# A change to a kernel

A Trainium2 kernel in raw Bass. Each change is traced through the code before it is run; then its result is given, and at the end why.

## The inputs

From the reference program:

~~~python
D_MODEL = 1024
BATCH = 1
SEQ = 128
DEPTH = 2
DEC_BATCH = 1
DEC_SEQ = 128
PAST_LEN = 128
GRID_W = 64
NORM_EPS = 1e-6
MLA_HEADS = 4
MLA_NOPE = 128
MLA_ROPE = 64
MLA_V = 128
Q_LORA = 384
KV_LORA = 256
ROPE_BASE = 10000.0
MLA_SCALE = (MLA_NOPE + MLA_ROPE) ** -0.5
Q_BLOCK = 128
GDN_HEADS = 4
GDN_DK = 64
GDN_DV = 64
GDN_CONV = 3
GDN_CHUNK = 64
RWKV_HEADS = 4
RWKV_N = 64
RWKV_W_LORA = 64
RWKV_A_LORA = 64
RWKV_G_LORA = 128
RWKV_GN_EPS = 64e-5
N_EXPERTS = 64
TOP_K = 8
N_GROUPS = 8
TOPK_GROUPS = 4
D_EXPERT = 256
D_SHARED = 256
ROUTE_SCALE = 2.5
MOE_BLOCK = 128
MLA_W = MLA_HEADS * MLA_V
GDN_QK = GDN_HEADS * GDN_DK
GDN_W = GDN_HEADS * GDN_DV
RWKV_W = RWKV_HEADS * RWKV_N
MIX_W = MLA_W + GDN_W + RWKV_W
GDN_CONV_CH = 2 * GDN_QK + GDN_W
P_MLA = Q_LORA + KV_LORA + MLA_ROPE
P_GDN = GDN_CONV_CH + GDN_W + 4 * GDN_HEADS
P_RWKV = 3 * RWKV_W + 2 * RWKV_W_LORA + 2 * RWKV_A_LORA + RWKV_G_LORA
P_IN = P_MLA + P_GDN + P_RWKV
~~~

The reference program's inputs, by name, type and shape:

~~~text
x_prompt: float32 [1, 128, 1024]
x_sample: float32 [1, 128, 1024]
cache_mla_ckv: float32 [1, 2, 128, 256]
cache_mla_kpe: float32 [1, 2, 128, 64]
state_gdn: float32 [1, 2, 2, 4, 64, 64]
state_rwkv: float32 [1, 2, 2, 4, 64, 64]
c: float32 [1, 1024]
c_ctx: float32 [1024]
ada_w: float32 [2, 1024, 6144]
ada_b: float32 [2, 6144]
norm1: float32 [2, 1024]
w_in: float32 [2, 1024, 2896]
mla_q_norm: float32 [2, 384]
mla_w_uq: float32 [2, 384, 768]
mla_kv_norm: float32 [2, 256]
mla_w_ukv: float32 [2, 256, 1024]
gdn_conv: float32 [2, 3, 768]
gdn_a_log: float32 [2, 2, 4]
gdn_dt_bias: float32 [2, 2, 4]
gdn_norm: float32 [2, 64]
rwkv_mu_prev: float32 [2, 1152]
rwkv_mu_next: float32 [2, 1152]
rwkv_w0: float32 [2, 2, 256]
rwkv_w2: float32 [2, 2, 64, 256]
rwkv_a0: float32 [2, 2, 256]
rwkv_a2: float32 [2, 2, 64, 256]
rwkv_g2: float32 [2, 128, 256]
rwkv_k_k: float32 [2, 256]
rwkv_k_a: float32 [2, 256]
rwkv_r_k: float32 [2, 4, 64]
rwkv_gn_w: float32 [2, 256]
rwkv_gn_b: float32 [2, 256]
w_out: float32 [2, 1024, 1024]
norm2: float32 [2, 1024]
moe_router: float32 [2, 1024, 64]
moe_bias: float32 [2, 64]
moe_w_gu: float32 [2, 64, 1024, 512]
moe_w_down: float32 [2, 64, 256, 1024]
shared_w_gu: float32 [2, 1024, 512]
shared_w_down: float32 [2, 256, 1024]
norm_f: float32 [1024]
~~~

## The kernel

This version passes the check below. Parts that the changes do not touch are left out, as marked.

~~~python
from contextlib import ExitStack
import numpy as np
import concourse.bass as bass
from concourse import mybir
F32 = mybir.dt.float32
I32 = mybir.dt.int32
BF16 = mybir.dt.bfloat16
U32 = mybir.dt.uint32
ALU = mybir.AluOpType
ACT = mybir.ActivationFunctionType
AX = mybir.AxisListType.X
T = 128
D = 1024
KD = D // 128
LAYERS = 2
EPS = 1e-6
HEADS = 4
NOPE, ROPE, VDIM = 128, 64, 128
QL, KVL = 384, 256
MLA_SCALE = (NOPE + ROPE) ** -0.5
GRID_W = 64
ROPE_BASE = 10000.0
N = 64
GN_EPS = 64e-5
P_MLA = QL + KVL + ROPE
Z_G = P_MLA
Z_GATE = Z_G + 3 * HEADS * N
Z_AB = Z_GATE + HEADS * N
Z_R = Z_AB + 4 * HEADS
Z_K, Z_V = Z_R + 256, Z_R + 512
Z_WD, Z_AD, Z_GD = Z_R + 768, Z_R + 896, Z_R + 1024
P_IN = Z_R + 1152
ZC = 6
# ... lines 34 to 47 left out
CONV = 384
SHIFTED = [Z_G + CONV * c for c in range(2)] + [Z_R + CONV * c for c in range(3)]
# ... lines 50 to 76 left out
    c["far"] = -BIG * (p == f)
    c["eye"] = p % 64 == np.arange(64)[None, :]
    return np.concatenate([np.asarray(c[n], np.float32).reshape(T, -1) for n in CONSTS], 1)
# ... lines 80 to 87 stand in the diff
    both = [(g, b) for g in range(2) for b in range(2)]
    t = [(("T1", kind, g, b), "A") for g, b in both]
    for k in range(1, LEVELS):
# ... lines 91 to 98 left out
def plan(l):
# ... lines 100 to 103 left out
    for c in range(ZC):
        t += [(("z", c, g), "A") for g in range(2)]
        t += [(("modT",) + turning, "V")] if turning else []
        turning = None
        for la, j, q in chunk_parts(l, c):
# ... lines 109 to 120 stand in the diff
        t += [(("gate",) + GATES[i], "A"), (("mla", g, h), "V")]
    t += [(("qkT", g, s), "A") for g in range(2) for s in range(2)]
    t += [(("row", g, d), "A") for g in range(2) for d in range(2)]
# ... lines 124 to 143 left out
class Tiles:
    def __init__(self):
        self.order, self.index, self.who, self.rank, self.start, self.used = [], [], [], [], [], []
# ... lines 147 to 163 left out
    def filled(self, l, name):
        return self.start[l] + self.index[l][name] + 1
    def emptied(self, l, name):
        return self.rank[l][name]
# ... lines 168 to 200 left out
def build(nc, a, consts, outs):
    tiles = Tiles()
    y_prompt, y_sample, new_ckv, new_kpe, new_gdn, new_rwkv = outs
    with ExitStack() as ctx:
        def sb(name, n, parts=128):
            return ctx.enter_context(nc.sbuf_tensor(name, [parts, n], F32))
        def sem(name):
            return ctx.enter_context(nc.semaphore(name))
        ring = [sb(f"ring{s}", 4096) for s in range(SLOTS)]
        W1 = sb("W1", 8192)
        PR = sb("PR", 7168)
        C = sb("consts", CW)
        X = sb("x", 2 * D)
        HT = sb("hT", KD * 2 * T)
# ... lines 215 to 217 left out
        SM = sb("small", 1730)
        most = ctx.enter_context(nc.sbuf_tensor("more_blocks", [128, 1 + 2 * MORE], I32))
        P = ctx.enter_context(nc.psum_tensor("P", [128, 8, 512], F32))
        def cst(name, parts=128):
            o, w = CONSTS[name]
            return C[0:parts, o:o + w]
# ... lines 224 to 229 left out
        def v3(ap, k):
            return ap.rearrange("p (k n) -> p k n", k=k)
        ident = cst("ident")
# ... lines 233 to 237 left out
        small = {}
# ... lines 239 to 250 left out
        sm = {}
# ... lines 252 to 258 left out
        modT = sm["modT"].rearrange("p (l m k g) -> p l m k g", l=LAYERS, m=6, k=KD)
# ... lines 260 to 263 left out
        gg = sm["gg"].rearrange("p (d g h) -> p d g h", d=2, g=2)
        beta = sm["beta"].rearrange("p (d g h) -> p d g h", d=2, g=2)
        gc = sm["gcs"][:, 0:16].rearrange("p (d g h) -> p d g h", d=2, g=2)
        ngc = sm["ngc"].rearrange("p (d g h) -> p d g h", d=2, g=2)
        egc = sm["egs"][:, 0:16].rearrange("p (d g h) -> p d g h", d=2, g=2)
# ... lines 269 to 275 stand in the diff
                        ("qpe", 512), ("kT", 1536), ("v", 1536)]:
            mla[name] = W1[:, o:o + w]
            o += w
        cqn, ckvn, kpe = v3(mla["cqn"], 2), v3(mla["ckvn"], 3), v3(mla["kpe"], 3)
        cqT, ckvT = v3(mla["cqT"], 3), v3(mla["ckvT"], 2)
        kpeT = mla["kpeT"][0:64, :]
        qpe, kT, vv = v3(mla["qpe"], 2), v3(mla["kT"], HEADS), v3(mla["v"], 3)
# ... lines 283 to 286 left out
        qT = HT[:, 0:1024].rearrange("p (h g t) -> p h g t", h=HEADS, g=2)
# ... lines 288 to 308 left out
        nat = []
# ... lines 310 to 320 left out
        wdT = [v3(nat[g]["wdT"][0:64, :], 4) for g in range(2)]
# ... lines 322 to 361 left out
        const_in = sem("const_in")
# ... lines 363 to 368 left out
        filled = sem("tile_filled")
        empty = {"V": sem("tile_emptied_v"), "A": sem("tile_emptied_a")}
        x_done = sem("x_done")
        cT_ready = sem("cT_ready")
        small_in = sem("small_in")
        adab_in = sem("adab_in")
        mix_in = sem("mix_in")
        ctx_in = sem("ctx_in")
# ... lines 377 to 381 left out
        xn_ready = sem("xn_ready")
        mod_ready = sem("modulation_ready")
# ... lines 384 to 390 stand in the diff
        gates_a = sem("gates_a")
        cq_ready = sem("cq_ready")
        ckv_ready = sem("ckv_ready")
# ... lines 394 to 411 left out
        ckv_out = sem("ckv_stored")
# ... lines 413 to 428 left out
        xT = {"A": sem("xT_ready_a"), "V": sem("xT_ready_v")}
# ... lines 430 to 450 left out
        def _(sp):
# ... lines 452 to 462 left out
            for l in range(LAYERS):
                def piece(i, k, n, src):
# ... lines 465 to 468 left out
                    elif held:
                        sp.wait_ge(filled, tiles.filled(l, last_tile(held)))
# ... lines 471 to 477 left out
                for i, (what, _) in enumerate(PIECES[l]):
                    if what[0] == "ada":
                        la, j, q = what[1:]
                        piece(i, 2, 2048, pairs(a["ada_w"][la:la + 1, :, 2048 * j:2048 * j + 2048])[:, 2 * q:2 * q + 2, :])
                        if l == 0 and i == SLOTS - 1:
                            sp.dma_start(C[:, 128:], consts[:, 128:]).then_inc(const_in, 16)
# ... lines 484 to 507 left out
                def main_pair(p, u, first):
                    for i in range(2):
                        s = 2 * u + i
                        if first:
                            if s < 3:
                                sp.wait_ge(filled, tiles.filled(l, last_tile([w for w, t in PIECES[l] if t == s][-1])))
# ... lines 514 to 574 left out
            sp.wait_ge(ckv_out, 32 * LAYERS)
            sp.wait_ge(state_out, 32 * LAYERS)
        @block.tensor
        def _(pe):
            def tile(l, name):
                settled[0] = False
                i = tiles.index[l][name]
                assert i == order[0], name
                order[0] += 1
                if i >= 8:
                    need(l, tiles.order[l][i - 8])
                return P[:, i % 8, :]
            def need(l, name):
                pe.wait_ge(empty[tiles.who[l][name]], tiles.emptied(l, name))
# ... lines 589 to 593 left out
            def mm(out, lhsT, rhs, start, stop):
                return pe.matmul(out, lhsT, rhs, start=start, stop=stop)
            order, settled = [0], [False]
            cT = v3(sm["cT"], KD)
            for l in range(LAYERS):
# ... lines 599 to 605 left out
                def ada_part(la, j, q):
                    k_tile = tiles.index[l][("ada", la, j)]
                    if q == 0 and k_tile >= 8:
                        need(l, tiles.order[l][k_tile - 8])
                    w = v3(piece(("ada", la, j, q))[:, :], 2)
                    b = tile(l, ("ada", la, j)) if q == 3 else P[:, k_tile % 8, :]
                    pe.nop().then_inc(narrow_turns, 1)
                    for k in range(2):
                        for t in range(4):
                            last = pe.matmul(b[32 * t:32 * t + 32, :], cT[:, 2 * q + k, :],
                                             w[:, k, 512 * t:512 * t + 512], start=q == 0 and k == 0,
                                             stop=q == 3 and k == 1, skip_group_check=True)
                    last.then_inc(filled if q == 3 else ada_used, 1)
                    pe.nop().then_inc(narrow_turns, 1)
                def turn_ada(la, j):
                    b = tile(l, ("modT", la, j))
                    need(l, ("ada", la, j))
                    for k in range(4):
                        last = pe.transpose(b[:, 128 * k:128 * k + 128], stage.rearrange("r (p k) -> r k p", k=4)[:, k, :],
                                            ident)
                    last.then_inc(filled, 1)
# ... lines 627 to 638 left out
                def to_columns(which, xn_count):
                    for g in range(2):
                        for n in range(2):
                            b = tile(l, (which, g, n))
                            if n == 0:
                                pe.wait_ge(xn_ready, l * 4 + (xn_count + g))
                            for k in range(4):
                                src = (xs1 if which == "h1" else xs)[:, g, 512 * n:512 * n + 512]
# ... lines 647 to 653 stand in the diff
                for c in range(ZC):
                    w = v3(piece(("w_in", c))[:, 0:KD * ZW[c]], KD)
                    for g in range(2):
# ... lines 657 to 660 left out
                    if turning:
                        turn_ada(*turning)
                    turning = None
                    for la, j, q in chunk_parts(l, c):
# ... lines 665 to 687 stand in the diff
                    for k in range(3):
                        last = pe.transpose(b[:, 128 * k:128 * k + 128], cqn[:, g, 128 * k:128 * k + 128], ident)
                    last.then_inc(filled, 1)
                for blk in range(3):
                    b = tile(l, ("ckvT", blk))
                    pe.wait_ge(ckv_ready, l * 3 + (blk + 1))
# ... lines 694 to 700 stand in the diff
                    b = tile(l, ("qT", hp))
                    for h in (2 * hp, 2 * hp + 1):
                        for k in range(3):
# ... lines 704 to 706 left out
                for g in range(2):
                    b = tile(l, ("qpe", g))
                    for k in range(3):
# ... lines 710 to 715 stand in the diff
                    for h in range(HEADS):
                        last = turn_narrow(b[0:64, 128 * h:128 * h + 128], qpe[:, g, 64 * h:64 * h + 64], ident)
# ... lines 718 to 720 left out
                for h in range(HEADS):
                    b = tile(l, ("kT", h))
# ... lines 723 to 728 stand in the diff
                        w = ukv[:, k, :].rearrange("p (h n) -> p h n", h=HEADS)[:, :, NOPE:NOPE + VDIM]
                        last = mm(b, ckvT[:, k, 128 * blk:128 * blk + 128], w, k == 0, k == 1)
# ... lines 731 to 734 left out
                def score(g, h):
# ... lines 736 to 738 left out
                    mm(b[:, 0:128 * (1 + g)], qpeT[:, g, h, :], kpeT[:, keys], False, True).then_inc(filled, 1)
# ... lines 740 to 759 left out
                def solve(ki):
                    kind = KINDS[ki]
                    def blocks(out, lhsT, rhs):
                        for d in range(2):
                            for h in range(HEADS):
                                c0 = 64 * (4 * d + h)
# ... lines 766 to 807 left out
                    for g in range(2):
                        out = [tile(l, ("V", kind, g, d)) for d in range(2)]
                        need(l, ("U", kind, g, 0))
                        need(l, ("U", kind, g, 1))
                        for h in range(HEADS):
                            for d in range(2):
                                k0, m0 = 64 * d, 64 * (1 - d)
# ... lines 815 to 818 left out
                    for g in range(2):
# ... lines 820 to 822 left out
                        for h in range(HEADS):
                            for d in range(2):
                                m0 = 64 * (1 - d)
# ... lines 826 to 829 left out
                for g in range(2):
                    for s in range(2):
# ... lines 832 to 834 left out
                        for h in range(HEADS):
                            c0 = Z_G + 256 * s + 64 * h
# ... lines 837 to 854 left out
                for name, s in (("kS", 1), ("qS", 0)):
                    b = tile(l, (name, 1))
                    for d in range(2):
                        for h in range(HEADS):
                            c0 = 64 * (4 * d + h)
                            last = mm(b[:, c0:c0 + 64], qkT[1][:, s, h, :], S0g[:, d, h, :], True, True)
# ... lines 861 to 866 stand in the diff
                        c0 = Z_WD + 64 * q
                        last = turn_narrow(b[0:64, 128 * q:128 * q + 128], z[:, g, c0:c0 + 64], ident)
                    last.then_inc(filled, 1)
                    b = tile(l, ("gdT", g))
                    pe.transpose(b[:, 0:128], z[:, g, Z_GD:Z_GD + 128], ident).then_inc(filled, 1)
# ... lines 872 to 879 left out
                for g in range(2):
                    b = tile(l, ("rgate", g))
                    mm(b[:, 0:256], gdT[g], g2, True, True).then_inc(filled, 1)
# ... lines 883 to 892 left out
                b = tile(l, ("S", "gdn"))
                pe.wait_ge(kdec_ready, l + 1)
                for d in range(2):
                    for h in range(HEADS):
                        c0 = 64 * (4 * d + h)
# ... lines 898 to 910 left out
                for g in range(2):
                    pe.wait_ge(rwp, l * 4 + (2 + g + 1))
                    for name, src in (("KTt", Ktl), ("RT", Rt), ("BT", Bh), ("KhT", Kh)):
                        b = tile(l, (name, g))
                        for d in range(2):
                            for q in range(2):
                                c0 = 128 * (2 * d + q)
# ... lines 918 to 989 left out
                b = tile(l, ("S", "rwkv"))
# ... lines 991 to 1187 left out
        def _(act):
            def row(ap, l):
                return ap[l:l + 1, :].partition_broadcast(128)
            def f(l, name):
                act.wait_ge(filled, tiles.filled(l, name))
                return P[:, tiles.bank(l, name), :]
            def done(ins, name):
                assert tiles.rank[now[0]][name] == cnt[0] + 1 and tiles.who[now[0]][name] == "A", name
                cnt[0] += 1
                ins.then_inc(empty["A"], 1)
# ... lines 1198 to 1212 left out
            for l in range(LAYERS):
                now[0] = l
                act.wait_ge(x_done, l + 1)
                def stage_ada(la, j):
                    name = ("ada", la, j)
                    done(act.activation(stage, f(l, name), ACT.Copy), name)
                def norm(which, n):
                    for g in range(2):
                        ins = act.activation(W1[:, 6144:7168] if which == 0 else PR[:, 0:D], x[:, g, :], ACT.Square,
                                             accum_out=sm["ss"][:, g:g + 1])
# ... lines 1223 to 1227 left out
                    act.activation(sm["rs"][:, 2:4], sm["rs"][:, 0:2], ACT.Exp, scale=-0.5).then_inc(rs_ready, 1)
                def columns(which):
                    for h in range(2):
                        name = (f"h{which + 1}", 1, h)
                        b = f(l, name)
                        for k in range(4):
                            kk = 4 * h + k
                            last = act.activation(hT[:, kk, 128:256], b[:, 128 * k:128 * k + 128], ACT.Identity,
                                                  bias=modT[:, l, 3 * which, kk, 1:2],
                                                  scale=modT[:, l, 3 * which + 1, kk, 1:2])
# ... lines 1238 to 1243 left out
                for name in small:
                    act.dma_start(small[name], row(small_src[name], l)).then_inc(small_in, 16)
                conv = a["gdn_conv"]
                for j, (tap, mu) in enumerate(((0, "rwkv_mu_prev"), (2, "rwkv_mu_next"))):
                    act.dma_start(mix3[:, j, 0:768], conv[l:l + 1, tap, :].partition_broadcast(128)
                                  ).then_inc(mix_in, 16)
# ... lines 1250 to 1255 stand in the diff
                        done(act.activation(z[:, g, 512 * c:512 * c + ZW[c]], f(l, name)[:, 0:ZW[c]], ACT.Copy), name)
# ... lines 1257 to 1302 stand in the diff
                for blk in range(3):
                    name = ("ckvT", blk)
# ... lines 1305 to 1314 stand in the diff
                                        ACT.Copy), name)
                for h in range(HEADS):
                    name = ("kT", h)
                    done(act.activation(kT[:, h, :], f(l, name)[:, 0:384], ACT.Copy), name)
                act.wait_ge(filled, tiles.filled(l, ("v", 2)))
# ... lines 1320 to 1325 left out
                act.wait_ge(ckv_out, l * 32 + 32)
                def attend(n):
# ... lines 1328 to 1331 left out
                    ins = act.activation(prob[h % 2][:, 0:128 * nk], f(l, name)[:, 0:128 * nk], ACT.Exp,
                                         bias=sm["mx"][:, h:h + 1], scale=MLA_SCALE, accum_out=sm["sum"][:, h:h + 1])
# ... lines 1334 to 1366 left out
                act.wait_ge(filled, tiles.filled(l, ("mla", 1, 3)))
# ... lines 1368 to 1378 left out
                act.wait_ge(gates_v, l * 4 + 4)
                act.wait_ge(empty["V"], tiles.emptied(l, ("decay",)))
# ... lines 1381 to 1398 left out
                for g in range(2):
                    act.wait_ge(rw_v, l * 6 + (g + 1))
                    act.activation(nat[g]["lw"], nat[g]["lw"], ACT.Sigmoid)
                    act.activation(nat[g]["a"], nat[g]["a"], ACT.Sigmoid).then_inc(rw_a, 1)
# ... lines 1403 to 1412 left out
                def root(pi):
# ... lines 1414 to 1418 left out
                    act.activation(nq, nq, ACT.Exp, scale=-0.5).then_inc(fin_a, 1)
# ... lines 1420 to 1465 left out
                act.wait_ge(empty["V"], tiles.emptied(l, ("out", 1, 1)))
# ... lines 1467 to 1478 left out
                assert cnt[0] == max(r for n, r in tiles.rank[l].items() if tiles.who[l][n] == "A")
# ... lines 1480 to 1496 left out
                def turned(i, n):
                    act.wait_ge(t_full, n + 1)
                    act.activation(ohT[i], v3(P[:, tb, 256:512], 2), ACT.Copy)
                    act.activation(aeT[i], v3(P[:, tb, 0:256], 2), ACT.Copy).then_inc(t_ready, 1)
                def weights(i, n):
                    act.wait_ge(w_full, n + 1)
                    act.activation(slot_w[:, i:i + 1], P[:, gb, 0:1], ACT.Copy).then_inc(w_ready, 1)
                def y_parts(n):
                    act.wait_ge(y_full, n + 1)
                    for h in range(2):
                        act.activation(y_hi[:, h, :], P[:, xy[h], :], ACT.Copy).then_inc(hi_ready, 1)
                    for h in range(2):
                        act.wait_ge(rest_ready, 2 * n + (h + 1))
                        act.activation(y_mid[:, h, :], y_rest[:, h, :], ACT.Copy).then_inc(mid_ready, 1)
# ... lines 1511 to 1562 left out
            act.activation(sm["rs"][:, 2:4], sm["rs"][:, 0:2], ACT.Exp, scale=-0.5).then_inc(rs_ready, 1)
        @block.vector
        def _(dve):
            def f(l, name):
                dve.wait_ge(filled, tiles.filled(l, name))
                return P[:, tiles.bank(l, name), :]
            def done(ins, name):
                assert tiles.rank[now[0]][name] == cnt[0] + 1 and tiles.who[now[0]][name] == "V", name
                cnt[0] += 1
                ins.then_inc(empty["V"], 1)
            def tt(out, p, q, op):
                return dve.tensor_tensor(out, p, q, op)
# ... lines 1575 to 1583 left out
                dve.tensor_scalar(sm["ss"][:, 2:4], sm["ss"][:, 0:2], 1.0 / D, EPS, ALU.mult, ALU.add
                                  ).then_inc(ss_eps, 1)
                dve.wait_ge(rs_ready, n + 1)
            for l in range(LAYERS):
# ... lines 1588 to 1591 left out
                        dve.tensor_scalar((xs, xs1)[which == 0][:, g, :], x[:, g, :], sm["rs"][:, 2 + g:3 + g], None,
                                          ALU.mult).then_inc(xn_ready, 1)
# ... lines 1594 to 1605 left out
                def take_ada(la, j):
                    name = ("modT", la, j)
                    b = f(l, name)
                    groups = b.rearrange("p (k m h c) -> p m h k c", k=4, m=2, h=2)[:, :, :, :, 0:2]
                    for m in range(2):
                        last = tt(modT[:, la, 2 * j + m, :, :].rearrange("p (h k) g -> p h k g", h=2), groups[:, m, :, :, :],
                                  adabT[:, la, 2 * j + m, :].rearrange("p (h k a) -> p h k a", h=2, a=1
                                                                       ).to_broadcast([128, 2, 4, 2]), ALU.add)
                    done(last, name)
                    if j != 1:
                        dve.drain()
                        scale = modT[:, la, 1 if j == 0 else 4, :, :]
                        dve.tensor_scalar(scale, scale, 1.0, None, ALU.add)
                        dve.drain()
                        tt(scale, scale, wide(nT[:, j // 2, la, :], 2), ALU.mult)
                    dve.drain()
                    dve.nop().then_inc(mod_col if j == 0 else mod_ready, 1)
                normalise(l * 2, 0, l == 0)
                if l == 0:
                    dve.wait_ge(const_in, 16)
                dve.wait_ge(mix_in, l * 80 + 80)
                c0 = mix3[:, 2, 768:1920]
                tt(c0, mix3[:, 0, 768:1920], mix3[:, 1, 768:1920], ALU.add)
# ... lines 1629 to 1675 stand in the diff
                for blk, g in ((0, 0), (1, None), (2, 1)):
                    if g is None:
                        dve.wait_ge(ctx_in, l * 32 + 32)
                        dve.nop().then_inc(ckv_ready, 1)
# ... lines 1680 to 1683 left out
                    else:
# ... lines 1685 to 1690 left out
                        dve.drain()
                        tt(kpe[:, 2, :], kpe[:, 2, :], rt[:, 0, 0:64], ALU.add)
# ... lines 1693 to 1698 stand in the diff
                dve.drain()
                for g in range(2):
# ... lines 1701 to 1710 stand in the diff
                    if g == 0:
                        ins = dve.tensor_copy(qpe[:, 0, :], b[:, 0:256])
# ... lines 1713 to 1715 left out
                    else:
# ... lines 1717 to 1721 left out
                        for h in range(HEADS):
                            for s in range(2):
                                tt(dst[:, 2 * h:2 * h + 2, s, :], src[:, 2 * h:2 * h + 2, 1 - s, :],
                                   cst("sin").rearrange("p (a s n) -> p a s n", a=2, s=2)[:, :, s, :], ALU.mult)
                        tt(v3(qpe[:, 1, :], 4), v3(rt[:, 1, 0:256], 4), many(cst("cos"), 4), ALU.mult)
# ... lines 1727 to 1732 stand in the diff
                def largest(g, h):
                    b = f(l, ("score", g, h))
                    dve.tensor_reduce(sm["st8"][:, h:h + 1], b[:, 0:128 * (1 + g)], AX, ALU.max)
# ... lines 1736 to 1751 left out
                    done(dve.tensor_scalar(z[:, g, 128 * h:128 * h + 128], f(l, name)[:, 0:128], sm["st8"][:, 4:5],
                                           None, ALU.mult), name)
# ... lines 1754 to 1792 left out
                dve.wait_ge(filled, tiles.filled(l, ("mla", 1, 3)))
                for g in range(2):
                    dve.wait_ge(empty["A"], tiles.emptied(l, ("row", g, 1)))
# ... lines 1796 to 1839 left out
                for g in range(2):
# ... lines 1841 to 1847 left out
                    dve.tensor_scalar(nq[g][:, 4:8], st8[g][:, 0:4], EPS, None, ALU.add).then_inc(rw_v, 1)
                for g in range(2):
                    dve.wait_ge(rw_a, l * 4 + (g + 1))
                    dve.tensor_scalar(nat[g]["lw"], nat[g]["lw"], -float(np.exp(-0.5)), None, ALU.mult).then_inc(rwp, 1)
# ... lines 1852 to 1916 left out
                        dve.wait_ge(empty["A"], tiles.emptied(l, ("cc", g)))
# ... lines 1918 to 2035 left out
                assert cnt[0] == max(r for n, r in tiles.rank[l].items() if tiles.who[l][n] == "V")
# ... lines 2037 to 2051 left out
                def x_half(i, n):
                    dve.wait_ge(xT_full, n + 1)
                    dve.tensor_copy(xe[i][:, 4:8, :], v3(P[:, xy[1], :], 4)).then_inc(xT["V"], 1)
# ... lines 2055 to 2136 left out
                dve.scalar_tensor_tensor(out=xo[:, g, :], in0=x[:, g, :], scalar=sm["rs"][:, 2 + g:3 + g], in1=normf,
                                         op0=ALU.mult, op1=ALU.mult).then_inc(y_ready, 1)
        @block.gpsimd
        def _(pool):
            pool.memset(sm["cT"], 0.0).then_inc(zeroed, 1)
            pool.wait_ge(const_in, 16)
            pool.wait_ge(ident_in, 16)
# ... lines 2144 to 2154 stand in the diff
                            if k == 0:
                                pool.wait_ge(at_ready, l * 4 + (2 * ki + g + 1))
                            elif k == 2:
                                pool.wait_ge(tt_ready, l * 4 + (2 * ki + g + 1))
                            elif k > 2:
                                pool.wait_ge(filled, tiles.filled(l, ("X", kind, g, k - 2, 1)))
# ... lines 2161 to 2167 left out
                for g in range(2):
                    pool.wait_ge(empty["A"], tiles.emptied(l, ("rows", g, 1)))
# ... lines 2170 to 2214 left out
                        pool.tensor_tensor(hit, hit, many(cst("index", 1), MORE // 2), ALU.mult)
# ... lines 2216 to 2247 left out
def kernel(**inputs):
# ... lines 2249 to 2259 left out
    outs = [nc.dram_tensor(f"out_{i}", s, F32, kind="ExternalOutput").ap() for i, s in enumerate(_OUTS)]
# ... lines 2261 to 2263 left out
~~~

## The check

Each version is built for the chip and then run in the instruction-level simulator with its race detector on. The run must end, and the outputs must be finite and agree with the reference within bounds. A version can fail by a data race, a semaphore race, a deadlock, NaN or inf, wrong values, a read of memory that it has not written, or a refusal by the build. The simulator fills memory that was never written with NaN and refuses most reads of bytes that still belong to an earlier tile.

## Change 1, to the kernel above

~~~diff
--- before.py
+++ after.py
@@ -80,8 +80,11 @@
 GATES = [(w, q, n) for w in range(2) for q in range(2) for n in range(2)]
 ATTEND = [(g, h) for g in range(2) for h in range(HEADS)]
 KINDS = ["gdn", "rwkv"]
+CONVS = [(g, c) for c in range(5) for g in range(2)]
 def chunk_parts(l, c):
-    return [(l, 1, c - 1)] if 1 <= c <= 4 else []
+    return [(l, 1, q) for q in {1: [0], 2: [1], 3: [2, 3]}.get(c, [])]
+def chunk_convs(c):
+    return CONVS[0:4] if c == 3 else []
 def ahead_parts(l):
     return [(l + 1, 0, q) for q in range(4)] if l + 1 < LAYERS else []
 def solve_tiles(kind):
@@ -109,12 +112,14 @@
             if q == 3:
                 t += [(("ada", la, j), "A")]
                 turning = (la, j)
-    t += [((s, g, c), "V") for g in range(2) for c in range(5) for s in ("zp", "zn")]
-    t += [(("ada", l, 2), "A"), (("decay",), "V")]
-    t += [(("cqT", g), "A") for g in range(2)] + [(("ckvT", b), "A") for b in range(3)] + [(("modT", l, 2), "V")]
-    t += [(("qT", k), "A") for k in range(2)] + [(("qpe", g), "V") for g in range(2)]
+        t += [(("conv",) + q, "A") for q in chunk_convs(c)]
+    t += [(("conv",) + q, "A") for q in CONVS[4:8]]
+    t += [(("cqT", g), "A") for g in range(2)] + [(("ckvT", b), "A") for b in range(3)]
+    t += [(("conv",) + q, "A") for q in CONVS[8:10]]
+    t += [(("qT", k), "A") for k in range(2)] + [(("qpe", g), "V") for g in range(2)] + [(("ada", l, 2), "A")]
     t += [(("qpeT", g), "A") for g in range(2)]
-    t += [(("kT", h), "A") for h in range(HEADS)] + [(("v", b), "V") for b in range(3)]
+    t += [(("kT", h), "A") for h in range(HEADS)] + [(("modT", l, 2), "V"), (("decay",), "V")]
+    t += [(("v", b), "V") for b in range(3)]
     t += [(("score", g, h), "A") for g, h in ATTEND[0:2]]
     for i, (g, h) in enumerate(ATTEND):
         t += [(("pT", g, h), "V")] + [(("score",) + q, "A") for q in ATTEND[i + 2:i + 3]]
@@ -269,7 +274,8 @@
         egs = sm["egs"][:, 16:32].rearrange("p (d g h) -> p d g h", d=2, g=2)
         comb = sm["comb"].rearrange("p (g e) -> p g e", g=2)
         mix3 = v3(PR[:, 0:5760], 3)
-        conv_t = [PR[:, 5760:6144], PR[:, 6144:6528]]
+        conv_sq = [PR[:, 5760:6272], PR[:, 6272:6784]]
+        conv_t = [[W1[:, o:o + CONV], W1[:, o + CONV:o + 2 * CONV]] for o in range(4160, 7232, 2 * CONV)]
         o = 0
         mla = {}
         for name, w in [("cqn", 768), ("ckvn", 768), ("kpe", 192), ("cqT", 768), ("ckvT", 768), ("kpeT", 384),
@@ -384,7 +390,11 @@
         mod_col = sem("first_modulation_ready")
         ada_used = sem("modulation_weights_used")
         z_mid = sem("z_scaled")
-        conv_done = sem("conv_done")
+        conv_in = sem("neighbours_scaled")
+        lora_z = sem("lora_inputs_ready")
+        latent_sq = sem("latent_squares_ready")
+        latent_eps = sem("latent_mean_square_ready")
+        latent_rs = sem("latent_rstd_ready")
         silu_done = sem("z_activated")
         mix_c = sem("centre_weight_ready")
         gates_v = sem("gates_v")
@@ -647,7 +657,16 @@
                                 last = pe.transpose(b[:, 128 * k:128 * k + 128],
                                                     src.rearrange("r (p k) -> r k p", k=4)[:, k, :], ident)
                             last.then_inc(filled, 1)
+                def convolve(g, c):
+                    n = CONVS.index((g, c))
+                    b = tile(l, ("conv", g, c))[:, 0:CONV]
+                    pe.wait_ge(z_mid, l * 10 + n + 1)
+                    mm(b, cst("prev"), conv_t[n % 4][0], True, False)
+                    mm(b, cst("next"), conv_t[n % 4][1], False, False)
+                    mm(b, ident, z[:, g, SHIFTED[c]:SHIFTED[c] + CONV], False, True).then_inc(filled, 1)
                 to_columns("h1", 1)
+                if l == 0:
+                    pe.wait_ge(const_in, 16)
                 need(l, ("h1", 0, 1))
                 need(l, ("h1", 1, 1))
                 turning = None
@@ -665,23 +684,10 @@
                         ada_part(la, j, q)
                         if q == 3:
                             turning = (la, j)
-                need(l, ("z", ZC - 1, 1))
-                if l == 0:
-                    pe.wait_ge(const_in, 16)
-                for g in range(2):
-                    for c, c0 in enumerate(SHIFTED):
-                        for s, shift in (("zp", "prev"), ("zn", "next")):
-                            b = tile(l, (s, g, c))
-                            mm(b[:, 0:CONV], cst(shift), z[:, g, c0:c0 + CONV], True, True).then_inc(filled, 1)
-                for q in range(4):
-                    ada_part(l, 2, q)
-                b = tile(l, ("decay",))
-                pe.wait_ge(gates_v, l * 4 + 4)
-                for d in range(2):
-                    gd = gg[:, d, :, :]
-                    mm(b[:, 8 * d:8 * d + 8], cst(f"tri{d}"), gd, True, True)
-                    last = mm(b[:, 16 + 8 * d:24 + 8 * d], cst(f"strict{1 - d}"), gd, True, True)
-                last.then_inc(filled, 1)
+                    for q in chunk_convs(c):
+                        convolve(*q)
+                for q in CONVS[4:8]:
+                    convolve(*q)
                 for g in range(2):
                     b = tile(l, ("cqT", g))
                     pe.wait_ge(cq_ready, l * 2 + (g + 1))
@@ -694,7 +700,8 @@
                     for k in range(2):
                         pe.transpose(b[:, 128 * k:128 * k + 128], ckvn[:, blk, 128 * k:128 * k + 128], ident)
                     turn_narrow(b[0:64, 256:384], kpe[:, blk, :], ident).then_inc(filled, 1)
-                turn_ada(l, 2)
+                for q in CONVS[8:10]:
+                    convolve(*q)
                 uq = v3(piece("uq")[:, 0:3 * 768], 3)
                 need(l, ("cqT", 1))
                 for hp in range(2):
@@ -710,6 +717,8 @@
                         w = uq[:, k, :].rearrange("p (h n) -> p h n", h=HEADS)[:, :, NOPE:NOPE + ROPE]
                         last = mm(b[:, 0:256], cqT[:, k, 128 * g:128 * g + 128], w, k == 0, k == 2)
                     last.then_inc(filled, 1)
+                for q in range(4):
+                    ada_part(l, 2, q)
                 for g in range(2):
                     b = tile(l, ("qpeT", g))
                     pe.wait_ge(qpe_ready, l * 2 + (g + 1))
@@ -723,6 +732,14 @@
                     for k in range(2):
                         last = mm(b[:, 0:384], ukv[:, k, 256 * h:256 * h + 128], ckvT[:, k, :], k == 0, k == 1)
                     last.then_inc(filled, 1)
+                turn_ada(l, 2)
+                b = tile(l, ("decay",))
+                pe.wait_ge(gates_v, l * 4 + 3)
+                for d in range(2):
+                    gd = gg[:, d, :, :]
+                    mm(b[:, 8 * d:8 * d + 8], cst(f"tri{d}"), gd, True, True)
+                    last = mm(b[:, 16 + 8 * d:24 + 8 * d], cst(f"strict{1 - d}"), gd, True, True)
+                last.then_inc(filled, 1)
                 for blk in range(3):
                     b = tile(l, ("v", blk))
                     for k in range(2):
@@ -861,6 +878,7 @@
                     last.then_inc(filled, 1)
                 for la, j, q in ahead_parts(l):
                     ada_part(la, j, q)
+                pe.wait_ge(lora_z, l + 1)
                 for g in range(2):
                     b = tile(l, ("wdT", g))
                     for q in range(4):
@@ -1250,6 +1268,42 @@
                     act.dma_start(mix3[:, j, 768:1920], row(a[mu], l)).then_inc(mix_in, 16)
                 act.dma_start(mix3[:, 2, 0:768], conv[l:l + 1, 1, :].partition_broadcast(128)
                               ).then_inc(mix_in, 16)
+                def latent_squares():
+                    act.dma_start(ckvn[:, 1, :], a["cache_mla_ckv"][0, l:l + 1, :, :].rearrange("a t c -> (a t) c")
+                                  ).then_inc(ctx_in, 16)
+                    act.dma_start(kpe[:, 1, :], a["cache_mla_kpe"][0, l:l + 1, :, :].rearrange("a t c -> (a t) c")
+                                  ).then_inc(ctx_in, 16)
+                    for g in range(2):
+                        act.activation(cqn[:, g, :], z[:, g, 0:QL], ACT.Square, accum_out=sm["ss"][:, 4 * g:4 * g + 1])
+                        act.drain()
+                        act.activation(ckvn[:, 2 * g, :], z[:, g, QL:QL + KVL], ACT.Square,
+                                       accum_out=sm["ss"][:, 4 * g + 1:4 * g + 2])
+                        act.drain()
+                    act.nop().then_inc(latent_sq, 1)
+                def convolved(g, c):
+                    name = ("conv", g, c)
+                    done(act.activation(z[:, g, SHIFTED[c]:SHIFTED[c] + CONV], f(l, name)[:, 0:CONV],
+                                        ACT.Silu if c < 2 else ACT.Copy), name)
+                def gates():
+                    act.drain()
+                    act.nop().then_inc(silu_done, 1)
+                    for g in range(2):
+                        act.activation(z[:, g, Z_GATE:Z_GATE + 256], z[:, g, Z_GATE:Z_GATE + 256], ACT.Silu)
+                    act.activation(beta, z[:, :, Z_AB + 8:Z_AB + 16].rearrange("p g (d h) -> p d g h", d=2), ACT.Sigmoid)
+                    act.wait_ge(gates_v, l * 4 + 1)
+                    act.activation(sm["nalog"], small["a_log"], ACT.Exp)
+                    act.activation(sm["t16"], sm["t16"], ACT.Exp)
+                    act.drain()
+                    act.activation(sm["t16"], sm["t16"], ACT.Ln, bias=1.0).then_inc(gates_a, 1)
+                    act.wait_ge(gates_v, l * 4 + 2)
+                    act.activation(sm["nqk"], sm["nqk"], ACT.Ln)
+                    act.drain()
+                    act.activation(sm["nqk"], sm["nqk"], ACT.Exp, scale=-0.5).then_inc(gates_a, 1)
+                    act.wait_ge(ckv_ready, l * 3 + 3)
+                    act.dma_start(new_ckv[0, l:l + 1, :, :].rearrange("a t c -> (a t) c"), ckvn[:, 0, :]
+                                  ).then_inc(ckv_out, 16)
+                    act.dma_start(new_kpe[0, l:l + 1, :, :].rearrange("a t c -> (a t) c"), kpe[:, 0, :]
+                                  ).then_inc(ckv_out, 16)
                 for c in range(ZC):
                     for g in range(2):
                         name = ("z", c, g)
@@ -1257,46 +1311,19 @@
                     for la, j, q in chunk_parts(l, c):
                         if q == 3:
                             stage_ada(la, j)
-                act.dma_start(ckvn[:, 1, :], a["cache_mla_ckv"][0, l:l + 1, :, :].rearrange("a t c -> (a t) c")
-                              ).then_inc(ctx_in, 16)
-                act.dma_start(kpe[:, 1, :], a["cache_mla_kpe"][0, l:l + 1, :, :].rearrange("a t c -> (a t) c")
-                              ).then_inc(ctx_in, 16)
-                for g in range(2):
-                    act.activation(cqn[:, g, :], z[:, g, 0:QL], ACT.Square, accum_out=sm["ss"][:, 4 * g:4 * g + 1])
-                    act.drain()
-                    act.activation(ckvn[:, 2 * g, :], z[:, g, QL:QL + KVL], ACT.Square,
-                                   accum_out=sm["ss"][:, 4 * g + 1:4 * g + 2])
-                    act.drain()
-                act.nop().then_inc(gates_a, 1)
-                for g in range(2):
-                    for c in range(5):
-                        act.wait_ge(conv_done, l * 10 + (5 * g + c + 1))
-                        c0 = SHIFTED[c]
-                        if c < 2:
-                            act.activation(z[:, g, c0:c0 + CONV], z[:, g, c0:c0 + CONV], ACT.Silu)
-                        if c == 4:
-                            act.activation(z[:, g, Z_WD:Z_WD + 128], z[:, g, Z_WD:Z_WD + 128], ACT.Tanh)
-                            act.activation(z[:, g, Z_GD:Z_GD + 128], z[:, g, Z_GD:Z_GD + 128], ACT.Sigmoid)
-                    act.activation(z[:, g, Z_GATE:Z_GATE + 256], z[:, g, Z_GATE:Z_GATE + 256], ACT.Silu
-                                   ).then_inc(silu_done, 1)
-                act.wait_ge(gates_v, l * 4 + 1)
-                act.activation(beta, z[:, :, Z_AB + 8:Z_AB + 16].rearrange("p g (d h) -> p d g h", d=2), ACT.Sigmoid)
-                act.activation(sm["nalog"], small["a_log"], ACT.Exp)
-                act.activation(sm["t16"], sm["t16"], ACT.Exp)
-                act.drain()
-                act.activation(sm["t16"], sm["t16"], ACT.Ln, bias=1.0).then_inc(gates_a, 1)
-                act.wait_ge(gates_v, l * 4 + 2)
-                act.activation(sm["rs"][:, 0:4], sm["st8"][:, 0:4], ACT.Ln)
-                act.activation(sm["nqk"], sm["nqk"], ACT.Ln)
-                act.drain()
-                act.activation(sm["rs"][:, 0:4], sm["rs"][:, 0:4], ACT.Exp, scale=-0.5)
-                act.activation(sm["nqk"], sm["nqk"], ACT.Exp, scale=-0.5).then_inc(gates_a, 1)
-                act.wait_ge(ckv_ready, l * 3 + 3)
-                act.dma_start(new_ckv[0, l:l + 1, :, :].rearrange("a t c -> (a t) c"), ckvn[:, 0, :]
-                              ).then_inc(ckv_out, 16)
-                act.dma_start(new_kpe[0, l:l + 1, :, :].rearrange("a t c -> (a t) c"), kpe[:, 0, :]
-                              ).then_inc(ckv_out, 16)
-                stage_ada(l, 2)
+                    if c == 1:
+                        latent_squares()
+                    if c == 2:
+                        act.wait_ge(latent_eps, l + 1)
+                        act.activation(sm["rs"][:, 0:4], sm["st8"][:, 0:4], ACT.Ln)
+                        act.drain()
+                        act.activation(sm["rs"][:, 0:4], sm["rs"][:, 0:4], ACT.Exp, scale=-0.5).then_inc(latent_rs, 1)
+                    for q in chunk_convs(c):
+                        convolved(*q)
+                    if c == 3:
+                        gates()
+                for q in CONVS[4:8]:
+                    convolved(*q)
                 for g in range(2):
                     name = ("cqT", g)
                     done(act.activation(cqT[:, :, 128 * g:128 * g + 128], v3(f(l, name)[:, 0:384], 3), ACT.Copy), name)
@@ -1305,10 +1332,19 @@
                     b = f(l, name)
                     act.activation(ckvT[:, :, 128 * blk:128 * blk + 128], v3(b[:, 0:256], 2), ACT.Copy)
                     done(act.activation(kpeT[:, 128 * blk:128 * blk + 128], b[0:64, 256:384], ACT.Copy), name)
+                for q in CONVS[8:10]:
+                    convolved(*q)
                 for hp in range(2):
                     name = ("qT", hp)
                     done(act.activation(qT[:, 2 * hp:2 * hp + 2, :, :].rearrange("p h g t -> p (h g t)"), f(l, name),
                                         ACT.Copy), name)
+                for g in range(2):
+                    act.activation(z[:, g, Z_WD:Z_WD + 128], z[:, g, Z_WD:Z_WD + 128], ACT.Tanh)
+                for g in range(2):
+                    act.activation(z[:, g, Z_GD:Z_GD + 128], z[:, g, Z_GD:Z_GD + 128], ACT.Sigmoid)
+                act.drain()
+                act.nop().then_inc(lora_z, 1)
+                stage_ada(l, 2)
                 for g in range(2):
                     name = ("qpeT", g)
                     done(act.activation(qpeT[:, g, :, :].rearrange("p h t -> p (h t)"), f(l, name)[0:64, :],
@@ -1629,47 +1665,25 @@
                 dve.drain()
                 dve.tensor_scalar(c0, c0, -1.0, 1.0, ALU.mult, ALU.add).then_inc(mix_c, 1)
                 dve.drain()
-                take_ada(l, 1)
-                for g in range(2):
-                    for c, c0 in enumerate(SHIFTED):
-                        m0 = CONV * c
-                        bp, bn = f(l, ("zp", g, c)), f(l, ("zn", g, c))
-                        done(tt(conv_t[0], bp[:, 0:CONV], mix3[:, 0, m0:m0 + CONV], ALU.mult), ("zp", g, c))
-                        done(tt(conv_t[1], bn[:, 0:CONV], mix3[:, 1, m0:m0 + CONV], ALU.mult), ("zn", g, c))
-                        dve.drain()
-                        tt(conv_t[0], conv_t[0], conv_t[1], ALU.add)
-                        dve.drain()
-                        dve.wait_ge(z_mid, l * 10 + (5 * g + c + 1))
-                        tt(z[:, g, c0:c0 + CONV], z[:, g, c0:c0 + CONV], conv_t[0], ALU.add).then_inc(conv_done, 1)
-                        dve.drain()
-                dve.wait_ge(small_in, l * (16 * 13) + 16 * 13)
-                dve.wait_ge(gates_a, l * 3 + 1)
-                dtb = small["dt"].rearrange("p (d a h) -> p d a h", d=2, a=1).to_broadcast([128, 2, 2, 4])
-                tt(gg, z[:, :, Z_AB:Z_AB + 8].rearrange("p g (d h) -> p d g h", d=2), dtb, ALU.add)
-                dve.drain()
-                dve.scalar_tensor_tensor(out=sm["t16"], in0=sm["gg"], scalar=-1.0, in1=sm["gg"], op0=ALU.mult,
-                                         op1=ALU.min).then_inc(gates_v, 1)
+                def neighbours(n):
+                    g, c = CONVS[n]
+                    zc = z[:, g, SHIFTED[c]:SHIFTED[c] + CONV]
+                    if n >= 4:
+                        dve.wait_ge(filled, tiles.filled(l, ("conv",) + CONVS[n - 4]))
+                    tt(conv_t[n % 4][0], zc, mix3[:, 0, CONV * c:CONV * c + CONV], ALU.mult)
+                    tt(conv_t[n % 4][1], zc, mix3[:, 1, CONV * c:CONV * c + CONV], ALU.mult).then_inc(conv_in, 1)
+                dve.wait_ge(latent_sq, l + 1)
                 for g in range(2):
                     dve.tensor_scalar(sm["st8"][:, 2 * g:2 * g + 1], sm["ss"][:, 4 * g:4 * g + 1], 1.0 / QL, EPS,
                                       ALU.mult, ALU.add)
-                    dve.tensor_scalar(sm["st8"][:, 2 * g + 1:2 * g + 2], sm["ss"][:, 4 * g + 1:4 * g + 2], 1.0 / KVL,
-                                      EPS, ALU.mult, ALU.add)
-                dve.wait_ge(silu_done, l * 2 + 2)
-                for g in range(2):
-                    qk = z[:, g, Z_G:Z_G + 512]
-                    tt(nat[0]["wdT"], qk, qk, ALU.mult)
-                    dve.drain()
-                    dve.tensor_reduce(sm["nqk"][:, 8 * g:8 * g + 8], v3(nat[0]["wdT"], 8), AX, ALU.add)
-                    dve.drain()
-                dve.tensor_scalar(sm["nqk"], sm["nqk"], EPS, None, ALU.add).then_inc(gates_v, 1)
-                dve.wait_ge(gates_a, l * 3 + 2)
-                dve.scalar_tensor_tensor(out=sm["gg"], in0=sm["gg"], scalar=0.0, in1=sm["t16"], op0=ALU.max,
-                                         op1=ALU.add)
-                dve.tensor_scalar(sm["nalog"], sm["nalog"], -1.0, None, ALU.mult)
-                dve.drain()
-                nal = sm["nalog"].rearrange("p (d a h) -> p d a h", d=2, a=1).to_broadcast([128, 2, 2, 4])
-                tt(gg, gg, nal, ALU.mult).then_inc(gates_v, 1)
-                dve.wait_ge(gates_a, l * 3 + 3)
+                    last = dve.tensor_scalar(sm["st8"][:, 2 * g + 1:2 * g + 2], sm["ss"][:, 4 * g + 1:4 * g + 2], 1.0 / KVL,
+                                             EPS, ALU.mult, ALU.add)
+                last.then_inc(latent_eps, 1)
+                dve.wait_ge(empty["A"], tiles.emptied(l, ("z", 2, 1)))
+                for n in range(4):
+                    neighbours(n)
+                dve.wait_ge(small_in, l * (16 * 13) + 16 * 13)
+                dve.wait_ge(latent_rs, l + 1)
                 for g in range(2):
                     dve.scalar_tensor_tensor(out=cqn[:, g, :], in0=z[:, g, 0:QL], scalar=sm["rs"][:, 2 * g:2 * g + 1],
                                              in1=small["q_norm"], op0=ALU.mult, op1=ALU.mult).then_inc(cq_ready, 1)
@@ -1693,6 +1707,29 @@
                     dve.scalar_tensor_tensor(out=ckvn[:, blk, :], in0=z[:, g, QL:QL + KVL],
                                              scalar=sm["rs"][:, 2 * g + 1:2 * g + 2], in1=small["kv_norm"],
                                              op0=ALU.mult, op1=ALU.mult).then_inc(ckv_ready, 1)
+                dve.wait_ge(empty["A"], tiles.emptied(l, ("z", 3, 1)))
+                dtb = small["dt"].rearrange("p (d a h) -> p d a h", d=2, a=1).to_broadcast([128, 2, 2, 4])
+                tt(gg, z[:, :, Z_AB:Z_AB + 8].rearrange("p g (d h) -> p d g h", d=2), dtb, ALU.add)
+                dve.drain()
+                dve.scalar_tensor_tensor(out=sm["t16"], in0=sm["gg"], scalar=-1.0, in1=sm["gg"], op0=ALU.mult,
+                                         op1=ALU.min).then_inc(gates_v, 1)
+                dve.wait_ge(silu_done, l + 1)
+                for g in range(2):
+                    qk = z[:, g, Z_G:Z_G + 512]
+                    sq = conv_sq[g]
+                    tt(sq, qk, qk, ALU.mult)
+                    dve.drain()
+                    dve.tensor_reduce(sm["nqk"][:, 8 * g:8 * g + 8], v3(sq, 8), AX, ALU.add)
+                dve.drain()
+                dve.tensor_scalar(sm["nqk"], sm["nqk"], EPS, None, ALU.add).then_inc(gates_v, 1)
+                dve.wait_ge(gates_a, l * 2 + 1)
+                dve.scalar_tensor_tensor(out=sm["gg"], in0=sm["gg"], scalar=0.0, in1=sm["t16"], op0=ALU.max,
+                                         op1=ALU.add)
+                dve.tensor_scalar(sm["nalog"], sm["nalog"], -1.0, None, ALU.mult)
+                dve.drain()
+                nal = sm["nalog"].rearrange("p (d a h) -> p d a h", d=2, a=1).to_broadcast([128, 2, 2, 4])
+                tt(gg, gg, nal, ALU.mult).then_inc(gates_v, 1)
+                dve.wait_ge(gates_a, l * 2 + 2)
                 for g in range(2):
                     dve.tensor_scalar(sm["nqk"][:, 8 * g:8 * g + 4], sm["nqk"][:, 8 * g:8 * g + 4], N ** -0.5, None,
                                       ALU.mult)
@@ -1701,10 +1738,13 @@
                     qk = v3(z[:, g, Z_G:Z_G + 512], 8)
                     tt(qk, qk, wide(sm["nqk"][:, 8 * g:8 * g + 8], 64), ALU.mult).then_inc(fin_v, 1)
                 dve.nop().then_inc(gates_v, 1)
-                name = ("decay",)
-                dve.tensor_scalar(sm["ngc"], f(l, name)[:, 0:16], -1.0, None, ALU.mult)
-                done(dve.tensor_copy(sm["gcs"], f(l, name)[:, 0:32]), name)
-                take_ada(l, 2)
+                take_ada(l, 1)
+                dve.wait_ge(empty["A"], tiles.emptied(l, ("z", 4, 1)))
+                for n in range(4, 8):
+                    neighbours(n)
+                dve.wait_ge(empty["A"], tiles.emptied(l, ("z", 5, 1)))
+                for n in range(8, 10):
+                    neighbours(n)
                 for g in range(2):
                     name = ("qpe", g)
                     b = f(l, name)
@@ -1727,6 +1767,10 @@
                         dve.drain()
                         tt(qpe[:, 1, :], qpe[:, 1, :], rt[:, 0, 0:256], ALU.add).then_inc(qpe_ready, 1)
                         done(dve.nop(), name)
+                take_ada(l, 2)
+                name = ("decay",)
+                dve.tensor_scalar(sm["ngc"], f(l, name)[:, 0:16], -1.0, None, ALU.mult)
+                done(dve.tensor_copy(sm["gcs"], f(l, name)[:, 0:32]), name)
                 for blk in range(3):
                     name = ("v", blk)
                     done(dve.tensor_copy(vv[:, blk, :], f(l, name)), name)
@@ -2144,11 +2188,10 @@
             pool.tensor_copy(identb, ident).then_inc(identb_ready, 1)
             for l in range(LAYERS):
                 pool.wait_ge(mix_c, l + 1)
-                for g in range(2):
-                    for c, c0 in enumerate(SHIFTED):
-                        pool.wait_ge(filled, tiles.filled(l, ("zn", g, c)))
-                        zc = z[:, g, c0:c0 + CONV]
-                        pool.tensor_tensor(zc, zc, mix3[:, 2, CONV * c:CONV * c + CONV], ALU.mult).then_inc(z_mid, 1)
+                for n, (g, c) in enumerate(CONVS):
+                    pool.wait_ge(conv_in, l * 10 + n + 1)
+                    zc = z[:, g, SHIFTED[c]:SHIFTED[c] + CONV]
+                    pool.tensor_tensor(zc, zc, mix3[:, 2, CONV * c:CONV * c + CONV], ALU.mult).then_inc(z_mid, 1)
                 for ki, kind in enumerate(KINDS):
                     for k in range(LEVELS):
                         for g in range(2):
~~~

### Trace

1. Hunks in order.
 - Schedule: `CONVS` is added, `chunk_parts` issues two parts at c=3, and `chunk_convs` is added.
 - `plan`: `zp`/`zn` tiles become ten `conv` tiles owned by ACT; `ada 2`, `modT 2` and `decay` move later.
 - Buffers: `conv_sq` is PR 5760:6784; `conv_t` becomes four pairs in W1 4160:7232.
 - Semaphores: `conv_done` is replaced by `conv_in`, `lora_z`, `latent_sq`, `latent_eps` and `latent_rs`.
 - PE: `convolve` is added, the `const_in` wait moves earlier, `ada 2`, `turn_ada(l, 2)` and `decay` move, and a `lora_z` wait is added.
 - ACT: latent squares at c=1, rstd at c=2, convolutions and `gates()` at c=3, Tanh/Sigmoid after `qT`.
 - DVE: `neighbours`, reordered latent and gate work, `take_ada` and `decay` moved.
 - Pool: the centre scaling follows `conv_in`.

2. Column coverage. Z_G=704, Z_GATE=1472, Z_AB=1728, Z_R=1744. SHIFTED is 704, 1088, 1744, 2128, 2512. Convs 0 to 3 end at 1472; chunk 2 ends at 1536, and DVE waits for `("z", 2, 1)`. Convs 4 to 7 end at 2512 against 2560, under `("z", 4, 1)`. Convs 8 and 9 end at 2896, under `("z", 5, 1)`. Every column is filled before `neighbours` reads it.

3. Arithmetic. Before, the shift matrix multiplied z and the result was scaled per column. Now `conv_t` is z times the column weight and the shift follows. A column weight commutes with a row shift. `mm(..., True, False)`, `(False, False)`, `(False, True)` form one group of 384 columns in one bank, started by one clearing matmul. Operands are SBUF and the output is PSUM, so the engines are legal and the value is the same sum.

4. Is W1 4160:7232 free? The widths 768+768+192+768+768+384+512 put `kT` at 4160:5696 and `v` at 5696:7232. The pairs start at 4160, 4928, 5696, 6464. The norm scratch at 6144:7168 is written by ACT before the z copies that DVE waits on. `kT` is written after ACT's `f` on later PE tiles, hence after conv 9's reads; `v` comes later still. Reuse at n=4 waits for conv 0 `filled`, and n=9 waits for conv 5. No overlap remains.

5. The z handshake. DVE's second product increments `conv_in`; Pool waits for `l * 10 + n + 1`, scales `zc` and increments `z_mid`; PE waits for the same count; ACT overwrites z after `filled`. Layer 0 runs 1, 5, 10; layer 1 runs 11 to 20. DVE's first product precedes the second in a strict FIFO, so Pool's write follows both reads.

6. Banks. `ada 1` now stands eight tiles after `z(0,0)`: eight z tiles, then ada. Part q=0 at c=1 needs `z(0,0)` emptied, and no tile in between shares that bank. `ada 2` looks back eight to `ckvT1`; `modT 2` looks back to `qpe1`, which DVE empties before `take_ada(l, 2)`. These close.

7. Rank order. ACT's plan is z0..z3, ada 1, conv 0-3, z4, z5, conv 4-7, cqT, ckvT, conv 8-9, qT, ada 2, qpeT, kT, and the code follows it. DVE's is modT 1, qpe, modT 2, decay, v, and the code follows that too. The `done` asserts hold over these printed tiles.

8. Waiting cycles. ACT at c=2 waits for `latent_eps`, which DVE gives after `latent_sq` from c=1. At c=3, conv 0 needs DVE's `neighbours(0)`, which needs only z2. `gates()` needs gates_v 1 and 2; DVE reaches them after `latent_rs`, z3 and `silu_done`, all earlier on ACT. `ckv_ready` needs the context DMAs issued at c=1. `take_ada(l, 1)` needs modT at c=4, after ACT leaves `gates()`. No cycle among these. PE now takes `uq` before the `ada 2` parts; the list `PIECES` is left out, so whether the loads follow that order cannot be settled here.

9. Counters. `gates_a` falls from three to two per layer and its waits are `l * 2 + 1` and `l * 2 + 2`. `gates_v` still gains four; the third is the finished gg, so decay's `l * 4 + 3` suffices. `silu_done` becomes one per layer with `l + 1`. `nop` signals on ACT follow `drain`. These agree.

10. DVE neighbours. `tt(gg)`, drain, t16 is ordered. The two `conv_sq` buffers keep the second square off the first reduction; each reduction follows a drain, and a drain precedes the EPS addition. nalog is drained before gg uses it. Nothing loose is printed. Whether another buffer lies in PR 6528:6784 is in left-out lines.

11. ACT neighbours at c=1. The queue runs copies z(0,0), z(0,1), z(1,0), z(1,1), two `dma_start`, then `act.activation(cqn[:, g, :], z[:, g, 0:QL], ACT.Square, ...)`. For g=0 that reads bytes that z(0,0)'s copy wrote on the same engine, with no `drain` between. Does a semaphore order them? ACT last waited for z(1,1) `filled`. PE's fill of z(1,1) needed the tile eight back, which is an h1 tile, not z(0,0). The one `need` on z(0,0) is in `ada_part` q=0, after z(1,1). No wait closes the pair. FIFO order gives issue order, and the Trainium skill's VectorE page warns that its pipeline flush does not make a same-engine read-after-write safe, naming a ScalarE accumulator read stale by the next op. It also says that one intervening DVE op removed the stale read, and here three copies intervene; so stale silicon data is unlikely, but an ordering by wait or drain is absent.

12. Was it ordered before? The old squares followed z(5,1), whose tile looked back eight past z(5,0), ada, z4, z3 and z(2,1) to z(2,0). PE waited for z(2,0) emptied, so ACT's wait on z(5,1) carried the completion of every chunk 0 and 1 copy. Moving the squares to c=1 removes that chain. The later squares follow `act.drain()` and are covered.

13. The same question at Tanh. `convolved` for conv 8 and 9 writes z 2512:2896, then two qT copies, then `ACT.Tanh` on `Z_WD` = 2512 in place, without a drain. qT0 looks back eight to conv 7 and qT1 to cqT0; `uq` needs cqT1. None covers conv 8 or 9. Formerly the Tanh followed a `conv_done` wait on DVE's write. This is a second unordered read-after-write on one engine. By contrast, the rs pair has `Ln`, `drain`, `Exp`.

14. Weighing. Values, banks, ranks and counters close. The first fault met is z(0,0) against the first Square, on every schedule; Tanh follows. A detector that takes ACT's FIFO order as enough would let both through, which keeps a pass possible. The unseen `PIECES` order adds some deadlock risk. The forecast is a data race on z between ACT's own copy and Square.

Verdict before the run: it fails with a data race (chance of passing: 40 in 100).

### Result

The version failed with a data race.

~~~text
RaceCondition: Single-core race (core 0)
READ(z) without proper synchronization with prior op WRITE(z) which is Activation instruction #40, but this READ is only synchronized with Activation instructions through #21.
Prior Instruction I-8116 : ACT Activation wait:S[tile_filled]>=7 out=[dt.float32@z_set:[[6144, 128], [1, 512]]] in=[dt.float32@P_set+3072:[[4096, 128], [1, 512]], 0, 1, 0] func=ActivationFunctionType.Copy  update:S[tile_emptied_a]++1
Current Instruction I-8125 : ACT Activation out=[dt.float32@W1_set:[[8192, 128], [1, 384]], dt.float32@small_set:[[1730, 128], [1, 1]]] in=[dt.float32@z_set:[[6144, 128], [1, 384]], 0, 1, 0] func=ActivationFunctionType.Square 
~~~

## Trying a fix

Step 11 found this: I-8116, Activation #40, is the `z(0,0)` copy (512 columns, bank 6); I-8125 is the g=0 `Square` over 384 of them, synchronized only through #21. A drain must precede the squares. Step 13's `Tanh` pair needs one too.

~~~diff
--- before.py
+++ after.py
@@ -1270,4 +1270,5 @@
                               ).then_inc(mix_in, 16)
                 def latent_squares():
+                    act.drain()
                     act.dma_start(ckvn[:, 1, :], a["cache_mla_ckv"][0, l:l + 1, :, :].rearrange("a t c -> (a t) c")
                                   ).then_inc(ctx_in, 16)
@@ -1339,4 +1340,5 @@
                     done(act.activation(qT[:, 2 * hp:2 * hp + 2, :, :].rearrange("p h g t -> p (h g t)"), f(l, name),
                                         ACT.Copy), name)
+                act.drain()
                 for g in range(2):
                     act.activation(z[:, g, Z_WD:Z_WD + 128], z[:, g, Z_WD:Z_WD + 128], ACT.Tanh)
~~~

The first drain finishes the chunk 0 and 1 copies before either `Square` reads z; the second finishes convs 8 and 9 before `Tanh` and `Sigmoid`. `gates()` already starts with a drain. No semaphore count, tile rank or buffer changes, and a drain waits only for earlier ACT work, so it closes no new cycle. A second fault may still show: the left-out `PIECES` order or other users of PR 6528:6784. A pass is more likely than not. Chance of passing: 77 in 100.

The patched version passed the check.

The run confirms, in the simulator and not on a chip, that the two drains together order the pairs; neither was run alone. It cures the fault. "A drain must precede the squares" is too strong: ACT's wait for `("z", 1, 1)` emptied would also serve. "Needs one too" is too strong as well: a wait for `("conv", 1, 4)` emptied would order the `Tanh` pair. The drain's place before both context `dma_start`s makes them wait for the copies, which the pair does not need, and the other drain also holds `Tanh` for the qT copies.

## Why change 1 failed

The deciding rule comes from the message and the repair: a later instruction of the same engine that reads what an earlier one wrote in z needs a returned completion or a drain between them; queue order is not enough. Before the change, reuse of a PSUM bank carried that completion back to ACT. The PSUM page says drain waits for the engine to go idle. Chip harm is unclear: the VectorE page's stale reads were measured without such intervening copies.

The trace in hindsight. Step 11 decided it, with step 12 for the lost chain. Step 11's "The one `need` on z(0,0)" is short by one: `tile` repeats that wait for `ada 1` in the q=3 part, which also comes after z(1,1). Its "which is an h1 tile" rested on left-out plan lines: by the message z(0,0) is tile 6, so z(1,1) is tile 9 and looks back to tile 1, which the printed code does not identify; either way it precedes z(0,0). Its "unlikely" carries a DVE measurement over to ScalarE, a guess. Step 13's second pair is drained in the patched version; its failure alone was not run. Step 8 places `modT` 1 after ACT leaves `gates()`, which nothing requires: `z(4,0)`, `z(4,1)` and `modT` 1 look back to `z(2,1)`, `z(3,0)` and `z(3,1)`, and ACT empties these and `ada 1` before `gates()`. The message shows that the check is not the detector that step 14 allowed for, one that takes ACT's FIFO order as enough. The pass settles, for the simulator, the open doubts about `PIECES` order and PR 6528:6784.

To carry over. When an engine's read of its own earlier output is moved, or a write is moved onto the engine that reads it, check which wait or drain used to return that write's completion, here a PSUM bank reused eight tiles later, and whether it or another still stands between the pair.
